# A change to a kernel

A Trainium2 kernel in raw Bass. Each change is traced through the code before it is run; then its result is given, and at the end why.

## The inputs

From the reference program:

~~~python
D_MODEL = 1024
BATCH = 1
SEQ = 512
DEPTH = 1
CHUNK = 64
N_LEFT_CHUNKS = 8
BAND = (N_LEFT_CHUNKS + 1) * CHUNK
A_HEADS = 8
A_HEAD_DIM = 64
A_WIDTH = A_HEADS * A_HEAD_DIM
REL_CLIP = 256
B_HEADS = 8
B_HEAD_DIM = 64
B_WIDTH = B_HEADS * B_HEAD_DIM
IDX_HEADS = 8
IDX_DIM = 32
TOPK_MAX = 256
Q_BLOCK = 128
ROPE_THETA = 500000.0
ROT_DIM_B = B_HEAD_DIM // 4
ROT_DIM_IDX = IDX_DIM // 4
EPS = 1e-6
NEG = -1e30
SPLIT_SIZES = (
    A_WIDTH, A_WIDTH, A_WIDTH, A_WIDTH,
    B_WIDTH, B_HEAD_DIM, B_HEAD_DIM, B_WIDTH,
    IDX_HEADS * IDX_DIM, IDX_DIM, IDX_HEADS,
    D_MODEL, D_MODEL,
)
IN_WIDTH = sum(SPLIT_SIZES)
DEPTH_2 = 2
N_MIXERS = 2
N_A_LAYERS = (DEPTH_2 + 1) // 2
N_B_LAYERS = DEPTH_2 // 2
HG_HEADS = 6
HG_KDIM = 128
HG_VDIM = 128
HG_CHUNK = 64
HG_F = HG_HEADS * HG_KDIM
HG_V = HG_HEADS * HG_VDIM
MLA_HEADS = 6
MLA_Q_LORA = 384
MLA_KV_LORA = 256
MLA_NOPE = 128
MLA_ROPE = 64
MLA_QK = MLA_NOPE + MLA_ROPE
MLA_VDIM = 128
ROPE_THETA_2 = 10000.0
MIX_W = 768
def setup_inputs(seed=0):
    out = dict(first_inputs(seed))
    for name, value in second_inputs(seed + 1).items():
        if name != "x":
            out[name + "_2"] = value
    return out
def setup_inputs(seed=0):
    import zlib
    import numpy as np
    out = dict(_drawn_inputs(seed))
    spreads = {}
    factors = {'norm_gain': 3.452,
     'b_merge': 8.0,
     'rel_bias': 5.569,
     'mix_norm_g_2': 3.402,
     'ffn_norm_g_2': 2.84,
     'mem_norm_g_2': 8.0,
     'mem_q_norm_g_2': 8.0,
     'mem_k_norm_g_2': 8.0,
     'conv_b_2': 2.913,
     'hg_lb_logits_2': 2.902,
     'hg_out_norm_g_2': 4.622,
     'mla_qa_norm_g_2': 8.0,
     'mla_kva_norm_g_2': 8.0,
     'mla_q_norm_g_2': 8.0,
     'mla_k_norm_g_2': 8.0}
    for name, (base, spread) in spreads.items():
        noise = np.random.default_rng([zlib.crc32(name.encode()), seed]).standard_normal(out[name].shape)
        drawn = base * np.exp(spread * noise) if base else spread * noise
        out[name] = __import__('jax').numpy.asarray(drawn.astype(out[name].dtype))
    for name, factor in factors.items():
        out[name] = (out[name] * factor).astype(out[name].dtype)
    return out
~~~

## The kernel

This version passes the check below. Parts that the changes do not touch are left out, as marked.

~~~python
import itertools
from contextlib import ExitStack
import numpy as np
import concourse.bass as bass
from concourse import mybir
F32 = mybir.dt.float32
F32R = mybir.dt.float32r
I32 = mybir.dt.int32
I8 = mybir.dt.int8
ALU = mybir.AluOpType
ACT = mybir.ActivationFunctionType
P = 128
# ... lines 13 to 22 left out
DH = 64
NHEAD = 8
IDXH = 8
IDXD = 32
# ... lines 27 to 44 left out
class Job:
    def __init__(self, slabs, banks, kts, empties):
        self.slabs, self.banks, self.kts, self.empties = slabs, banks, kts, empties
        self.done = slabs[-1] + 1
    def bank(self, t=0):
        return PLACE[self.banks[t]]
def plan_stream():
    jobs, emptied, place, before, n, u, at_ = {}, [], [], [], 0, 0, 0
# ... lines 53 to 58 left out
        for _ in range(nbank):
# ... lines 60 to 67 left out
    for k in ("vbiw", "iq0", "iq1", "ikb"):
# ... lines 69 to 135 left out
JOBS, EMPTIED, PLACE, BEFORE, NSLAB = plan_stream()
# ... lines 137 to 176 left out
def build(nc, stream, xt_in, memt_in, pars, convp, consts, rope_tabs, toep, masks8, resets, cz_in, pos_in, out):
    with ExitStack() as ctx:
        BASE = 16512
        KB = 1024
        def at(name, shape, kb, dt=F32):
            return nc.alloc_sbuf_tensor_at(name, shape, dt, offset=BASE + int(kb * KB))
# ... lines 183 to 210 left out
        QA = at("QA", [P, 4, TOK], A0 + 0)
# ... lines 212 to 217 left out
        IQ = at("IQ", [P, 2, TOK], A0 + 48)
        IK = at("IK", [P, TOK], A0 + 52)
        COSI = at("COSI", [P, TOK], A0 + 54)
        SINI = at("SINI", [P, TOK], A0 + 56)
# ... lines 222 to 229 left out
        IXT = at("IXT", [P, 4, TOK], A0 + 71)
        IQT, IKT, KBTT = IXT[:, 0:2, :], IXT[0:IDXD, 2, :], IXT[0:DH, 3, :]
# ... lines 232 to 290 left out
        QRS = [at(f"QRS{h}", [P, TOK], A0 + kb, F32R) for h, kb in enumerate((38, 40, 42, 84, 86, 70))]
# ... lines 292 to 294 left out
        QMS1 = [at(f"QMS1{p}", [P, 2, TOK], kb, F32R) for p, kb in enumerate((28, 44))]
# ... lines 296 to 301 left out
        HALF = [slice(0, DH), slice(DH, P)]
# ... lines 303 to 340 left out
        slab_used = sem("slab_used")
# ... lines 342 to 348 left out
        tabs_in = sem("tabs_in")
# ... lines 350 to 402 left out
        iq_turned = [sem(f"iq_turned{i}") for i in range(2)]
        ik_turned = sem("ik_turned")
# ... lines 405 to 462 left out
        dve_chain = sem("dve_chain")
# ... lines 464 to 481 left out
        def flipped(s):
            if s["kind"] == "m0":
                return TB[:, :].rearrange("p (e w) -> p e w", e=2), PT[:, 0, :].rearrange("p (e w) -> p e w", e=2)
            pt = (PT2 if s["kind"] in "ab" else PT3) if s["g"] // 2 % 2 else PT
            return DBS[:, 0:2, 0:s["w"]], pt[:, :, 0:s["w"]]
        def steps_a():
            for p in range(4):
                for i in range(NT):
                    for e in range(2):
                        r = slice(DH * e, DH * e + DH)
# ... lines 492 to 494 left out
                        yield dict(qk=[(q, key_high(p, e)[:, 0:w]), (q, key_low(p, e)[:, 0:w])], w=w,
# ... lines 496 to 498 left out
                                   kind="a", grp=p)
        def steps_b():
            for p in range(4):
                for i in range(NT):
                    for e in range(2):
                        r, h = slice(DH * e, DH * e + DH), 2 * p + e
# ... lines 505 to 507 left out
                        yield dict(qk=[(q, KBH[:, 0:w]), (q, KBL[:, 0:w])], w=w,
# ... lines 509 to 511 left out
                                   kind="b", grp=p)
        def steps_m(l):
            for p in range(2):
                for i in range(NT):
                    for e in range(2):
                        r = slice(DH * e, DH * e + DH)
# ... lines 518 to 521 left out
                        yield dict(rq=RQM[:, c:c + 1], both=RQM[:, c - e:c - e + 2], qk=qk, w=MEM,
# ... lines 523 to 525 left out
                                   kind=f"m{l}", grp=p)
        def steps_l():
            for j in range(0, MLH, 2):
                for i in range(NT):
                    for e in range(2):
# ... lines 531 to 533 left out
                        yield dict(rq=HR[:, GROUPS["qn"][0] % 2, c, :],
# ... lines 535 to 540 left out
                                   kind="l", grp=h)
# ... lines 542 to 550 left out
        for name, it in (("ab", list(steps_a()) + list(steps_b())), ("m0", list(steps_m(0))),
                         ("lm", list(steps_lm()))):
            for s in it:
                s["g"], s["group"] = g, GROUP0[s["kind"]] + s["grp"]
                s["score"] = SCORE[name][g % 2]
                if s["kind"] == "m1":
                    s["score"] = DB[2][:, MEM * (g % 2):MEM * (g % 2) + MEM]
                earlier = [r["g"] for r in it if r.get("g", g) < g - g % 2 and (name != "lm" or r["kind"] == s["kind"])]
# ... lines 559 to 561 left out
            for s in it:
                if name == "lm":
                    s["left"] = {3: 12, 5: 15}.get(s["grp"], 0) if s["kind"] == "l" else 13 * s["grp"]
# ... lines 565 to 570 left out
        def _(sp):
# ... lines 572 to 578 left out
            for i, t in enumerate((COSI, SINI, COSB, SINB)):
                sp.dma_start(t[:, :], rope_tabs[i]).then_inc(tabs_in, 16)
            sp.dma_start(CZ[:, :], cz_in).then_inc(tabs_in, 16)
            sp.dma_start(CW[:, :, :, :], convp).then_inc(tabs_in, 16)
# ... lines 583 to 585 left out
            def turn(out, src, step, half, done):
                for at_ in range(0, src.shape[0], step):
                    for a, b in ((at_, at_ + half), (at_ + half, at_)):
                        sp.dma_start(out[a:a + half], src[b:b + half]).then_inc(done, 16)
# ... lines 590 to 593 left out
            turn(IQT[:, 0, :], IQ[:, 0, :], IDXD, IDXD // 8, iq_turned[0])
            sp.wait_ge(ik_made, 1)
            turn(IKT, IK[0:IDXD, :], IDXD, IDXD // 8, ik_turned)
            sp.wait_ge(act_emptied, EMPTIED[JOBS["iq1"].banks[0]][1])
            turn(IQT[:, 1, :], IQ[:, 1, :], IDXD, IDXD // 8, iq_turned[1])
            sp.wait_ge(act_emptied, EMPTIED[JOBS["ikb"].banks[0]][1])
# ... lines 600 to 613 left out
        def _(pool):
# ... lines 615 to 632 left out
            def low_in_halves(n):
                a, b = slice(0, SLAB // 2), slice(SLAB // 2, SLAB)
# ... lines 635 to 644 left out
            def query_rest(p):
                pool.wait_ge(qa_high, p + 1)
                nc.gpsimd.tensor_tensor(QAL[:, p, :], QA[:, p, :], QS[:, 2 * p, :].bitcast(F32),
# ... lines 648 to 652 left out
            n = JOBS["qa3"].done
# ... lines 654 to 667 left out
            lows(n, JOBS["za7"].done + SPLIT)
            lows(JOBS["za7"].done + SPLIT, HALVED[2])
# ... lines 670 to 712 left out
            lows(JOBS["uv1"].done + SPLIT, NSLAB)
        @block.tensor
        def _(pe):
# ... lines 716 to 723 left out
            def feature_tiles(name, hi, lo, n=TOK, xready=None, inputs=None):
# ... lines 725 to 728 left out
                for k in range(job.kts):
                    sl = job.slabs[k // 8]
                    s, c = sl % SPLIT, slice(P * (k % 8), P * (k % 8) + P)
# ... lines 732 to 742 left out
                    if k % 8 == 7 or k == job.kts - 1:
                        last.then_inc(slab_used, 1)
# ... lines 745 to 748 left out
            def packed_tiles(name, operands, part=None):
# ... lines 750 to 753 left out
                for a, (hi, lo) in enumerate(operands):
                    wait_empty(job.banks[a])
                    o = DB[job.bank(a)][:, :]
                    for k in range(job.kts):
                        i = a * job.kts + k
                        c = slice(P * i, P * i + P)
# ... lines 760 to 762 left out
                    if a == len(operands) - 1:
                        last.then_inc(slab_used, 1)
# ... lines 765 to 770 left out
            def token_tiles(name, hi, lo, n, tiles=NT, xready=None, part=None):
                job = JOBS[name]
                per = job.kts // len(job.slabs)
                for j, sl in enumerate(job.slabs):
                    s = sl % SPLIT
                    for kk in range(per):
# ... lines 777 to 783 left out
                        for t in range(tiles):
# ... lines 785 to 787 left out
                            c, ts = slice(n * kk, n * kk + n), slice(P * t, P * t + P)
# ... lines 789 to 793 left out
                        if kk == per - 1:
                            last.then_inc(slab_used, 1)
# ... lines 796 to 823 left out
            def attention(seg, banks_read, beside=None, pieces=lambda k: 2 * (k >= 2), third=(), turned=()):
                n, twos, late = len(seg), seg[0][0]["kind"] == "a", seg[0][0]["kind"] == "m1"
# ... lines 826 to 837 left out
                for k in range(n + 3 + late):
                    if k < n:
                        pair = seg[k]
# ... lines 841 to 846 left out
                        if pair[0]["kind"] == "a" and k == 0:
                            pe.wait_ge(qa_in, 48)
                            pe.wait_ge(ka_in, 32)
                        if pair[0]["kind"] == "b" and pair[0]["first"]:
                            pe.wait_ge(kb_low, 1)
                            pe.wait_ge(qs_low, 2 * pair[0]["grp"] + 2)
                        if pair[0]["kind"] == "m1":
                            pe.wait_ge(mk_low, 4)
                            pe.wait_ge(qm_low, 4)
                        if pair[0]["kind"] == "l" and pair[0]["first"]:
# ... lines 857 to 859 left out
                        for a, s in ([(a, s) for s in pair for a in parts] if pair[0]["kind"] == "m1" else itertools.product(parts, pair)):
# ... lines 861 to 865 left out
                    if twos and k >= 4 and k % 2 == 0:
                        values_of(seg[k - 4])
                    if late and k >= 4:
                        values_of(seg[k - 4])
                    if k >= 3 and not late and not (twos and k % 2):
                        values_of(seg[k - 3])
                    if 2 <= k < n + 2:
                        pair = seg[k - 2]
# ... lines 874 to 904 left out
            def head_spread(name, bank_=None):
# ... lines 906 to 912 left out
                if group == "mk":
                    c = slice(MEM * (q % 2), MEM * (q % 2) + MEM)
# ... lines 915 to 931 left out
            feature_job("ikb", xh, xl)
            pe.wait_ge(vb_turned, 2)
            feature_job("qa0", xh, xl)
# ... lines 935 to 938 left out
            for i in range(1, NT):
                for four in range(IDXH // 4):
# ... lines 941 to 943 left out
                        pe.wait_ge(irelu_done, n)
                    for h in range(4):
                        r = slice(IDXD * h, IDXD * h + IDXD)
                        mm(LOGIT[h][:, 0:P * (i + 1)], IQ[r, four, P * i:P * i + P], IK[r, 0:P * (i + 1)],
                           start=True, stop=True).then_inc(ilog_done, 1)
                        n += 1
                    feature_job(fill[n // 4 - 1], xh, xl)
            token_job("va", xh, xl, 512, part=va_part)
            for g in ("qb", "ga", "gb"):
                for k in range(4):
                    feature_job(f"{g}{k}", xh, xl)
            pe.wait_ge(irelu_done, n)
            pe.wait_ge(*emptied("ka3", dve_emptied))
            pe.wait_ge(*emptied("va"))
            gates = itertools.chain(*(feature_tiles(k, xh, xl) for k in [f"za{k}" for k in range(KD)] + ["zb0"]))
            attention(segments["ab"], [], gates, lambda k: 2 if k < 32 else 1, turned=[emptied("gb3"), (roped, 8)])
            assert JOBS["zb0"].bank() == JOBS["za6"].bank()
            for k in range(KD):
                for _ in feature_tiles(f"zb{k}", xh, xl) if k else gates:
                    pass
                if k == 0:
                    pe.wait_ge(o_out, 8)
                packed_job(f"pab{k}", [(lambda j: YAH[:, j, :], lambda j: YAL[:, j, :]),
                                       (lambda j: YBH[:, j, :], lambda j: YBL[:, j, :])])
            pe.drain().then_inc(arena_free, 1)
            for k in range(KD):
                feature_job(f"o1_{k}", lambda j: MH[:, j, :], lambda j: ML[:, j, :],
                            inputs=(lambda j: (zb_used, j + 1)) if k == 0 else None)
                if k == 0:
                    norm_sum(1, MEM)
                if k == 2:
                    norm_spread(1, MEM)
            def memory_halves(l):
                return lambda j: MXH[:, j, MEM * l:MEM * l + MEM], lambda j: MXL[:, j, MEM * l:MEM * l + MEM]
            for k in range(2):
                feature_job(f"mk0{k}", *memory_halves(0), n=MEM, xready=XLB[1])
            for k, _ in enumerate(token_tiles("mv0", *memory_halves(0), MEM, tiles=2)):
                if k == 3:
                    norm_sum(2)
                    norm_sum(3)
            for k in range(2):
                feature_job(f"mk1{k}", *memory_halves(1), n=MEM, xready=XLB[1] + KD)
            for k, _ in enumerate(token_tiles("mv1", *memory_halves(1), MEM, tiles=2)):
                if k == 3:
                    pe.wait_ge(std_done, 4)
                    for a in range(2):
                        head_sum("mk", a)
            pe.drain().then_inc(arena_free, 1)
            norm_spread(2)
            norm_spread(3)
            feature_job("qm00", xh, xl, inputs=lambda j: emptied(f"o1_{j}", dve_emptied))
            for a in range(2, 4):
                head_sum("mk", a)
            feature_job("qm01", xh, xl)
            for k in range(HG):
                feature_job(f"hf{k}", xh, xl)
                if k == 0:
                    for a in range(4):
                        head_spread(f"mk{a // 2}{a % 2}")
                if k == 1:
                    for a in range(2):
                        head_sum("qm0", a)
            for k in range(HG):
                feature_job(f"hq{k}", xh, xl)
# ... lines 1008 to 1014 stand in the diff
                    pe.wait_ge(lv_cp, n - 1)
                o = SC[n % 2]
                pe.wait_ge(lv_w, 10 * h + 1 if l == 7 else n + 1)
                for t in range(NT):
                    c = slice(P * t, P * t + P)
                    if l == 0:
                        row = HALF[t % 2]
                        last = mm(o[row, DH * (t // 2):DH * (t // 2) + DH], PB[:, n % 3, P * t:P * t + DH],
                                  PB[:, n % 3, P * t + DH:P * t + P], start=True, stop=True)
                    elif l < 7:
                        later = PB[:, n % 3, c].rearrange("p (n s m) -> p n s m", s=2, m=LEVELS[l])[:, :, 1, :]
                        last = mm(o[:, DH * t:DH * t + DH], PB[:, n % 3, c], later, start=True, stop=True)
                    elif l == 7:
                        last = mm(o[:, c], HK[:, h, c], HQ[:, h, c], start=True, stop=True)
                if l == 8:
                    for a, (j, i) in enumerate(((0, 1), (1, 2), (2, 3))):
                        mm(o[:, P * a:P * a + P], KX[:, P * j:P * j + P], QX[:, P * i:P * i + P], start=True, stop=True)
                    last = mm(o[:, 3 * P:4 * P], KX2[:, 0, :], QX[:, 2 * P:3 * P], start=True, stop=True)
                if l == 9:
                    mm(o[:, 0:P], KX2[:, 1, :], QX[:, 3 * P:4 * P], start=True, stop=True)
                    last = mm(o[:, P:2 * P], KX2[:, 2, :], QX[:, 3 * P:4 * P], start=True, stop=True)
                last.then_inc(lv_mm, 1)
            def own_tile(h):
                pe.wait_ge(lv_cp, 10 * h + 8)
                if h:
                    pe.wait_ge(ho_out, h)
                else:
                    pe.wait_ge(o_out, 10)
                if h >= 4:
                    pe.wait_ge(hs_done, HEADS[f"ho{h - 4}"][0] + 1)
                for i in range(NT):
                    mm(OB[:, P * i:P * i + P], HV[:, i, P * h:P * h + P], PT[:, h % 2, P * i:P * i + P],
                       start=(i == 0), stop=False)
            def other_tiles(h, first, end):
                pe.wait_ge(lv_cp, 10 * h + (9 if end == 4 else 10))
                for (j, i), a in CROSSED.items():
                    if first <= a < end:
                        last = mm(OB[:, P * i:P * i + P], HV[:, j, P * h:P * h + P], AX[:, a, :], start=False, stop=(a == 5))
                return last
            def output_ready(j):
                return (hs_done, HEADS[f"ho{WO0[j]}"][0] + 1) if WO0[j] < HG else (o_out, WO0[j] + 3)
            first, second = (feature_tiles(f"wo0{k}", lambda j: YH[:, WO0[j], :],
                                           lambda j: YL[:, YLSLOT[WO0[j]], :] if WO0[j] < HG else YLM[:, WO0[j] - HG, :],
                                           inputs=output_ready) for k in range(2))
            def output_spread(a):
                pe.wait_ge(*((ho_out, 4), (ho_out, 5), emptied("hg4", dve_emptied), (lv_cp, 59), (lv_cp, 60), (ho_out, 6))[a])
                head_spread(f"ho{a}", HOUT[a])
            pe.wait_ge(pt_done, segments["m0"][-1][0]["g"] // 2 + 1)
            gate = feature_tiles("hg0", xh, xl)
            for _ in range(2):
                next(gate)
            level(0, 0)
            for h in range(HG):
                tiles = GATE_AT.get(h, [1, 2, 3, 4, 5, 7, 7, 8])
                for l in range(10):
                    if l:
                        level(h, l)
                    if h and l == 6:
                        if h == 1:
                            pe.wait_ge(*emptied("hg0", dve_emptied))
                        if h == 4:
                            pe.wait_ge(hs_std, HEADS["ho2"][0] + 1)
                        head_sum(*(("hoa", h - 1) if h <= 3 else ("hob", h - 4)))
                    if (h, l) in SPREAD_AT:
# ... lines 1079 to 1108 left out
            def tail(l, hi, lo, ni, inputs, jobs=range(KD)):
# ... lines 1110 to 1121 left out
                with pe.Fori(1, FF // 2) as it:
                    for j in range(4):
# ... lines 1124 to 1126 left out
                        for k in range(KD):
                            c = slice(P * k, P * k + P)
# ... lines 1129 to 1132 left out
                        last.then_inc(slab_used, 1)
# ... lines 1134 to 1136 left out
                with pe.Fori(0, KD // 4) as it:
                    for j in range(4):
                        pe.wait_ge(dve_emptied, it * 4 + (d0 + j))
                        o = DB[j][:, :]
                        for k in range(FF):
                            sl = s0 + 3 * j + k // 8
                            s, c = sl % SPLIT, slice(P * (k % 8), P * (k % 8) + P)
# ... lines 1144 to 1150 left out
                            if k % 8 == 7 or k == FF - 1:
                                last.then_inc(slab_used, 1)
# ... lines 1153 to 1236 left out
        def _(act):
            A = nc.scalar.activation
            split_next = [0]
            def high(n, turn=0, turns=0):
                if n >= SPLIT:
                    act.wait_ge(slab_used, turn * turns + (n - SPLIT + 1))
# ... lines 1243 to 1248 left out
            def split_past(name):
                while split_next[0] < JOBS[name].done + SPLIT:
# ... lines 1251 to 1256 left out
            def job_ready(name):
                split_past(name)
                act.wait_ge(slab_used, JOBS[name].done)
            def evac(name, dst, func=ACT.Copy, t=0, width=TOK, **kw):
                job_ready(name)
# ... lines 1262 to 1302 left out
                  bias=col("eps", eps)).then_inc(hs_std, len(names))
            def attention(seg, after=None, ending=None, outputs=False):
                n = len(seg)
                def high_out(pair):
                    for s in pair:
                        if s["last"]:
                            act.wait_ge(pv_done, s["g"] // 2 + 1)
                            A(YH1[:, s["grp"] + 6 * (s["kind"] == "m1"), :], s["bank"][:, :], ACT.Copy).then_inc(o_high, 1)
                for k in range(n + 1):
                    if k == n and ending is not None:
                        ending()
                    if k < n:
                        for s in seg[k]:
                            g = s["g"]
                            act.wait_ge(bm_done, g + 1)
                            if g >= 4:
                                act.wait_ge(tr_done, g // 2 - 1)
                            A(PROB[g % 4][:, 0:s["w"]], SHIFT[g % 4][:, 0:s["w"]], ACT.Exp, scale=s.get("rq", -1.0),
                              bias=ST[:, g % 4:g % 4 + 1], accum_out=ST[:, 8 + g % 4:9 + g % 4]).then_inc(exp_done, 1)
                            if after is not None:
                                after(s)
                    if k >= 1:
                        s = seg[k - 1][0]
                        act.wait_ge(tr_done, s["g"] // 2 + 1)
                        left = s["g"] // 2 - (s["kind"] != "m0")
                        if left > 0:
                            act.wait_ge(pv_done, left)
                        tb, pt = flipped(s)
                        A(pt, tb, ACT.Copy).then_inc(pt_done, 1)
                    if outputs and k >= 3:
                        high_out(seg[k - 3])
                if outputs:
                    high_out(seg[n - 2])
                    high_out(seg[n - 1])
            act.dma_start(PAR[:, :], pars).then_inc(pars_in, 16)
            for k in range(1, KD, 2):
                act.dma_start(X[:, k, :], xt_in[k]).then_inc(x_in[k], 16)
            act.wait_ge(one_set, 1)
            A(ST[:, 30:31], ST[:, 31:32], ACT.Sqrt)
            high(0)
            act.wait_ge(pars_in, 16)
            for k in range(KD):
                act.wait_ge(x_in[k], 16)
                A(XH[:, k, :], X[:, k, :], ACT.Identity, scale=col("norm_gain", k)).then_inc(xh_done, 1)
            high(1)
            split_next[0] = SPLIT
            norm_squares(0, lambda k: X[:, k, :], lambda k: None, tiles=range(4))
            split_past("vbiw")
            norm_squares(0, lambda k: X[:, k, :], lambda k: None, tiles=(4, 5))
            split_past("iq0")
            norm_squares(0, lambda k: X[:, k, :], lambda k: None, tiles=(6, 7))
            job_ready("vbiw")
            act.wait_ge(acc_done, ACC[0] + KD - 1)
            A(SQ[0:72, 1, :], DB[JOBS["vbiw"].bank()][0:72, :], ACT.Copy).then_inc(act_emptied, 1)
            norm_std(0)
            evac("iq0", IQ[:, 0, :])
            split_past("iq1")
            act.wait_ge(lb_e, 1)
            A(LBC[:, 0:18], LBC[:, 0:18], ACT.Exp).then_inc(lb_e, 1)
            act.wait_ge(vb_turned, 1)
            turned = TB[:, :].rearrange("p (t n) -> p t n", n=P)
            act.wait_ge(col_ready, 1)
            for t in range(NT):
                A(IW[:, t, :], turned[:, t, DH:DH + IDXH], ACT.Identity, scale=ST[:, 20 + t:21 + t])
# ... lines 1367 to 1373 stand in the diff
            split_past("ikb")
            split_past("qa0")
            act.wait_ge(roped, 2)
            for a in range(1, P // IDXD):
                A(IK[IDXD * a:IDXD * a + IDXD, :], IK[0:IDXD, :], ACT.Copy).then_inc(ik_spread, 1)
            def first_query_high(p):
                act.wait_ge(dve_emptied, EMPTIED[JOBS[f"qa{p}"].banks[0]][1])
                A(QS[:, 2 * p, :], QA[:, p, :], ACT.Copy).then_inc(qa_high, 1)
            def first_key_high(p):
                act.wait_ge(dve_emptied, EMPTIED[JOBS[f"ka{p}"].banks[0]][1])
                A(key_high(p, 0), KA[:, p, :], ACT.Copy).then_inc(ka_high, 1)
            def rows_to(out, src, done):
                act.dma_start(out.bitcast(F32), src.bitcast(F32)).then_inc(done, 16)
            low_half, high_half = HALF
            even, odd = slice(0, NHEAD, 2), slice(1, NHEAD, 2)
            split_past("qa0")
            split_past("qa1")
            act.wait_ge(xl_done, KD)
            n = 0
            for i in range(1, NT):
                w = P * (i + 1)
                for h in range(IDXH):
                    act.wait_ge(ilog_done, n + 1)
                    if n >= 4:
                        act.wait_ge(iacc_done, n - 3)
                    A(RELU[n % 4][:, 0:w], LOGIT[n % 4][:, 0:w], ACT.Relu).then_inc(irelu_done, 1)
                    n += 1
                    if n in (8, 12):
                        first_query_high(n // 2 - 4)
                        first_query_high(n // 2 - 3)
                    if n == 12:
                        act.wait_ge(qa_high, 4)
                        rows_to(QS[high_half, odd, :], QS[high_half, even, :], qa_in)
                    if n == 24:
                        act.wait_ge(qa_low, 4)
                        act.wait_ge(qa_in, 16)
                        rows_to(QS[low_half, odd, :], QAL[high_half, :, :], qa_in)
                        rows_to(QS[high_half, even, :], QAL[low_half, :, :], qa_in)
                    if n in (4, 8):
                        split_past(f"qa{n // 4 + 1}")
                    elif n % 4 == 0:
                        split_past(f"ka{n // 4 - 3}")
            act.wait_ge(roped, 4)
            for p in range(2):
                act.dma_start(TP[:, p, :, :], toep[p]).then_inc(toep_in[p], 16)
            A(KBT[DH:P, :], KBT[0:DH, :], ACT.Copy).then_inc(kb_spread, 1)
            act.wait_ge(kb_spread, 1)
            A(KBH[:, :], KBT[:, :], ACT.Copy).then_inc(kb_high, 1)
            act.wait_ge(qa_in, 48)
            for p in KEY_ORDER[:2]:
                first_key_high(p)
            while split_next[0] < JOBS["va"].done + SPLIT - 1:
                if split_next[0] == JOBS["va"].done:
                    act.wait_ge(ka_low, 2)
                    for p in KEY_ORDER[2:]:
                        first_key_high(p)
                high(split_next[0])
                split_next[0] += 1
            for t in range(NT):
                if t < NT - 1:
                    act.wait_ge(va_part, t + 1)
                else:
                    split_past("va")
                A(VA[:, t, :], DB[JOBS["va"].bank(t)][:, :], ACT.Identity, scale=NR[:, t, :]).then_inc(act_emptied, 1)
# ... lines 1438 to 1466 left out
            def next_bias(s):
                done, at_ = divmod(s["g"] // 2 - 5, 4)
                if s is segments["ab"][s["g"] // 2][0] and at_ == 0 and done >= 0:
                    scaled_evac(f"za{done}", ZA[:, done, :], ACT.Identity, bias=col("bm0", done))
                if s["kind"] == "a" and s["last"]:
                    query_high(s["grp"])
                if s["kind"] == "a" and s["last"] and s["grp"] < 2:
# ... lines 1474 to 1505 left out
            def memory_values(l):
                job_ready(f"mv{l}")
# ... lines 1508 to 1559 left out
            def next_slab(s):
# ... lines 1561 to 1565 left out
                if s["g"] % 2 and k == 3:
                    act.wait_ge(slab_used, JOBS["hv0"].done)
# ... lines 1568 to 1576 left out
            act.wait_ge(slab_used, JOBS["hv1"].done)
# ... lines 1578 to 1664 left out
            def latent_high(name, hi, gain, sq):
                job_ready(name)
# ... lines 1667 to 1673 left out
            job_ready("kpe")
# ... lines 1675 to 1715 left out
            for k in range(3):
                job_ready(f"uqr{k // 2}")
# ... lines 1718 to 1745 left out
            def head_values(k):
                act.wait_ge(slab_used, JOBS[f"uv{k}"].done)
# ... lines 1748 to 1764 left out
        def _(dve):
# ... lines 1766 to 1783 left out
            def first_scaled(name):
                dve.wait_ge(slab_used, JOBS[name].done)
                b = DB[JOBS[name].bank()]
                V.tensor_tensor(b, b, ROOT0[:, :], ALU.mult).then_inc(xscaled, 1)
            def first_out(name, dst, scale=1.0):
                dve.wait_ge(slab_used, JOBS[name].done)
                V.scalar_tensor_tensor(dst, DB[JOBS[name].bank()], scale, ROOT0[:, :], ALU.mult, ALU.mult).then_inc(dve_emptied, 1)
# ... lines 1791 to 1797 left out
            def rope(r, x, cos, sin, turned, ready, rows=slice(0, P)):
                dve.wait_ge(*ready)
                if r:
                    dve.wait_ge(roped, r)
                link(V.tensor_tensor(TMP[rows, 0, :], turned, sin, ALU.mult))
                link(V.tensor_tensor(x, x, cos, ALU.mult))
                V.tensor_tensor(x, x, TMP[rows, 0, :], ALU.add).then_inc(roped, 1)
# ... lines 1805 to 1818 left out
            def head_copy(group, a, dst):
                g, names, m, nt = GROUPS[group]
                w = m * nt
                c = slice(w * a, w * a + w)
# ... lines 1823 to 1826 left out
                dve.wait_ge(hs_rb, q - q % 2 + 2 if name[:2] == "mk" else q + 1)
                if name[:2] == "mk":
                    return (SC[1], OB)[q // 2][:, MEM * (q % 2):MEM * (q % 2) + MEM]
                return (SC[1], OB)[q % 2][:, 0:n]
            def group_out(s):
                dve.wait_ge(pv_done, s["g"] // 2 + 1)
                p, src = s["grp"], s["bank"][:, :]
                if s["kind"] in "ab":
                    gate, hi, lo = (GA, YAH, YAL) if s["kind"] == "a" else (GB, YBH, YBL)
                    t = p
                    link(V.tensor_tensor(TMP[:, 0, :], src, gate[:, p, :], ALU.mult))
                    src = TMP[:, 0, :]
                    yield
                elif s["kind"] == "m0":
                    hi, lo, t = YH, YL, 6 + p
                else:
                    t = p + 6 * (s["kind"] == "m1")
                    dve.wait_ge(o_high, LATENT_OUT[t] - 10)
                    V.tensor_tensor(YL1[:, t, :], src, YH1[:, t, :].bitcast(F32), ALU.subtract).then_inc(o_out, 1)
                    return
                link(V.tensor_copy(hi[:, t, :], src))
                yield
                low = YLM[:, p, :] if s["kind"] == "m0" else lo[:, t, :]
                V.tensor_tensor(low, src, hi[:, t, :].bitcast(F32), ALU.subtract).then_inc(o_out, 1)
                if src is not s["bank"]:
                    dve.wait_ge(o_out, s["group"] + 1)
            def attention(seg, beside=None, keep=False, between=None):
                n, leaving = len(seg), []
                def normalise(pair):
                    for s in pair:
                        g = s["g"]
                        dve.wait_ge(exp_done, g + 1)
                        V.reciprocal(ST[:, 16 + g % 4:17 + g % 4], ST[:, 8 + g % 4:9 + g % 4]).then_inc(sums_done, 1)
                    for s in pair:
                        g, p = s["g"], PROB[s["g"] % 4][:, 0:s["w"]]
                        dve.wait_ge(sums_done, g + 1)
                        V.tensor_scalar(p, p, ST[:, 16 + g % 4:17 + g % 4], None, ALU.mult).then_inc(nrm_done, 1)
                late = seg[0][0]["kind"] == "m1"
                for k in range(n + 4 + late):
                    for _ in range(4 if beside is not None and k >= 2 else 0):
                        next(beside, None)
                    if 2 <= k < n + 2:
                        normalise(seg[k - 2])
                    if k < n:
                        for s in seg[k]:
                            g = s["g"]
                            if s["kind"] == "a" and s["first"]:
                                dve.wait_ge(toep_in[s["grp"] % 2], 16 * (1 + s["grp"] // 2))
                            dve.wait_ge(qk_done, seg[k][1]["g"] + 1 if s["kind"] == "m1" else g + 1)
                            if g >= 4:
                                dve.wait_ge(exp_done, g - 3)
                            least = ST[:, g % 4:g % 4 + 1]
                            last = V.tensor_tensor_reduce(out=SHIFT[g % 4][:, 0:s["w"]], in0=s["score"][:, 0:s["w"]], in1=s["bias"],
                                                          scale=-1.0, scalar=3.0e38, op0=ALU.add, op1=ALU.min, accum_out=least)
                            last.then_inc(score_read if "rq" in s else bm_done, 1)
                        if "rq" in s:
                            dve.wait_ge(score_read, s["g"] + 1 - SCALED0)
                            least = ST[:, s["g"] % 4 - 1:s["g"] % 4 + 1]
                            V.scalar_tensor_tensor(least, least, -1.0, s["both"], ALU.mult, ALU.mult).then_inc(bm_done, 2)
                    if between is not None and k <= n:
                        between(k)
                    if k >= 4 + late:
                        leaving += [group_out(s) for s in seg[k - 4 - late] if s["last"]]
                    if keep and k == n + 3:
# ... lines 1891 to 1897 stand in the diff
                    for _ in group:
                        pass
                dve.wait_ge(tr_done, seg[-1][0]["g"] // 2 + 1)
                return itertools.chain(*leaving)
            V.memset(ST[:, 31:32], 1.0).then_inc(one_set, 1)
            V.memset(PT[:, 0, :], 0.0).then_inc(zeros_set, 1)
            a, b = slice(0, SLAB // 2), slice(SLAB // 2, SLAB)
            dve.wait_ge(hi_half, 1)
            V.tensor_tensor(WL[:, 0, a], RAW[:, 0, a], WH[:, 0, a].bitcast(F32), ALU.subtract).then_inc(lo_half, 1)
            dve.wait_ge(hi_done, 1)
            V.tensor_tensor(WL[:, 0, b], RAW[:, 0, b], WH[:, 0, b].bitcast(F32), ALU.subtract).then_inc(lo_done, 1)
            dve.wait_ge(pars_in, 16)
            for k in range(KD):
                dve.wait_ge(x_in[k], 16)
                dve.wait_ge(xh_done, k + 1)
                V.scalar_tensor_tensor(XL[:, k, :], X[:, k, :], col("norm_gain", k), XH[:, k, :].bitcast(F32), ALU.mult,
                                       ALU.subtract).then_inc(xl_done, 1)
            for k in range(1, KD):
                add_square(0, k)
            dve.wait_ge(std_done, 1)
            norm_root(0)
            c0 = COLS["lb"][0]
            lg = [PAR[:, c0 + HG * j:c0 + HG * j + HG] for j in range(3)]
            mx, lb, om = LBC[:, 18:24], LBC[:, 24:30], LBC[:, 30:36]
            link(V.tensor_tensor(mx, lg[0], lg[1], ALU.max))
            link(V.tensor_tensor(mx, mx, lg[2], ALU.max))
            for j in range(2):
                link(V.tensor_tensor(LBC[:, 6 * j:6 * j + 6], lg[j], mx, ALU.subtract))
# ... lines 1926 to 1934 stand in the diff
            link(V.reciprocal(mx, mx))
            link(V.tensor_tensor(lb, LBC[:, 0:6], mx, ALU.mult))
            link(V.tensor_scalar(om, lb, -1.0, 1.0, ALU.mult, ALU.add))
            c1, c2 = COLS["final_gain"][0], COLS["mix0"][0]
            link(V.tensor_tensor(GAINQK, col("qn"), col("kn"), ALU.mult))
            for l in range(2):
# ... lines 1941 to 1950 stand in the diff
            n, off = 0, 0
            for i in range(1, NT):
                w = P * (i + 1)
                sc = MB[:, off:off + w]
                for h in range(IDXH):
                    dve.wait_ge(irelu_done, n + 1)
                    wt = IW[:, i, h:h + 1]
                    if h == 0:
                        V.tensor_scalar(sc, RELU[n % 4][:, 0:w], wt, None, ALU.mult).then_inc(iacc_done, 1)
                    else:
                        dve.wait_ge(iacc_done, n)
                        V.scalar_tensor_tensor(sc, RELU[n % 4][:, 0:w], wt, sc, ALU.mult, ALU.add).then_inc(iacc_done, 1)
                    n += 1
                    if n in (4, 8):
                        first_out(f"qa{n // 4 + 1}", QA[:, n // 4 + 1, :], DH ** -0.5)
                    elif n % 4 == 0:
                        first_out(f"ka{n // 4 - 3}", KA[:, n // 4 - 3, :])
                off += w
            dve.wait_ge(iacc_done, n)
            def selection():
                off = 0
                for i in range(1, NT):
                    w = P * (i + 1)
                    sc = MB[:, off:off + w]
                    link(V.memset(MB[0:CHUNK, off + w - CHUNK:off + w], BARRED))
                    for _ in range(TOPK // 8):
                        link(V.max(MX8[:, :], sc))
                        link(V.match_replace(sc, MX8[:, :], sc, TAKEN))
                        yield
                    link(V.tensor_scalar(sc, sc, 0.5 * (TAKEN + BARRED), NEG, ALU.is_gt, ALU.mult))
                    off += w
            chosen = selection()
            for _ in range(40):
                next(chosen)
            for k in range(8):
                first_scaled(SCALED[k])
                if 2 <= k < 6:
                    rope(2 + k, QB[:, k - 2, :], COSB[:, :], SINB[:, :], QBT[:, k - 2, :], (qb_turned, 16 * 4))
                for _ in range(3 if k < 2 else KD if k == 6 else 0):
                    next(chosen, None)
            def gates_scaled(k):
                if k and k % 4 == 0:
                    first_scaled(f"za{k // 4 - 1}")
                if k == 0:
                    dve.wait_ge(kb_high, 1)
                    V.tensor_tensor(KBL[:, :], KBT[:, :], KBH[:, :].bitcast(F32), ALU.subtract).then_inc(kb_low, 1)
                p, e = k // 4 - 1, k % 4 - 1
                if 0 <= p < 4 and 0 <= e < 2:
                    h = 2 * p + e
                    dve.wait_ge(qs_high, h + 1)
                    V.tensor_tensor(QS[HALF[1 - e], h, :], QB[HALF[e], p, :], QS[HALF[e], h, :].bitcast(F32),
                                    ALU.subtract).then_inc(qs_low, 1)
            attention(segments["ab"], between=gates_scaled)
            dve.wait_ge(o_out, 8)
            for k in range(KD):
                first_scaled(f"zb{k}")
                j = JOBS[f"pab{k}"]
                dve.wait_ge(slab_used, j.done)
                dve.wait_ge(za_gate, k + 1)
                V.tensor_tensor(TMP[:, 0, :], DB[j.bank()][:, :], ZA[:, k, :], ALU.mult).then_inc(dve_emptied, 1)
                dve.wait_ge(act_emptied, EMPTIED[JOBS[f"zb{k}"].banks[0]][1])
                V.tensor_tensor(TMP[:, 1, :], DB[j.bank(1)][:, :], SQ[:, k % 2, :], ALU.mult).then_inc(dve_emptied, 1)
                dve.wait_ge(dve_emptied, EMPTIED[j.banks[1]][1])
                link(V.tensor_tensor(TMP[:, 0, :], TMP[:, 0, :], TMP[:, 1, :], ALU.add))
                split_out(MH[:, k, :], ML[:, k, :], TMP[:, 0, :], zb_used)
# ... lines 2016 to 2021 left out
            for k in range(KD):
                j = JOBS[f"o1_{k}"]
                dve.wait_ge(slab_used, j.done)
                V.tensor_tensor(DB[j.bank()], DB[j.bank()], X[:, k, :], ALU.add).then_inc(sum_made, 1)
                for a in range(3 * k, min(3 * k + 3, 2 * KD)):
                    l, t = a // KD, a % KD
                    c = slice(MEM * l, MEM * l + MEM)
# ... lines 2029 to 2044 left out
            def memory_keys(l):
                for k in range(2):
                    j = JOBS[f"mk{l}{k}"]
                    dve.wait_ge(slab_used, j.done)
# ... lines 2049 to 2071 left out
            def root_scaled(name):
                dve.wait_ge(slab_used, JOBS[name].done)
# ... lines 2074 to 2242 left out
            def tail(l, ni, gain):
                link(V.memset(SC[1][:, :], 0.0))
                for k in range(KD):
                    j = JOBS[f"wo{l}{k}"]
                    dve.wait_ge(slab_used, j.done)
# ... lines 2248 to 2258 left out
                with dve.Fori(0, FF // 2) as it:
                    for jj in range(2):
                        pair = it * 2 + (base + jj)
                        for e, dst in ((0, SB), (1, PB)):
                            j = 2 * jj + e
                            dve.wait_ge(slab_used, it * 4 + (s0 + j + 1))
# ... lines 2265 to 2287 left out
                with dve.Fori(0, KD // 4) as it:
                    for j in range(4):
                        dve.wait_ge(slab_used, it * 12 + (s0 + 3 * j + 3))
# ... lines 2291 to 2352 left out
            rope(8, KPR[:, :], COSM[:, :], SINM[:, :], TB[:, :], (rot_done, 1))
# ... lines 2354 to 2371 left out
            rope(9, QR[:, 0, :], COSM[:, :], SINM[:, :], TB[:, :], (rot_done, 2))
# ... lines 2373 to 2382 left out
            rope(10, QR[:, 1, :], COSM[:, :], SINM[:, :], TB[:, :], (rot_done, 3))
            keys(0, 1)
            rope_low(0)
            rope(11, QR[:, 2, :], COSM[:, :], SINM[:, :], TB[:, :], (rot_done, 4))
# ... lines 2387 to 2402 left out
def host_layout(inputs):
# ... lines 2404 to 2407 left out
    qa, ka, va, ga, qb, kb, vb, gb, iq, ik, iw, za, zb = (w_in[:, o[i]:o[i + 1]] for i in range(13))
# ... lines 2409 to 2430 left out
    feature("ikb", np.concatenate([kb, ik, np.zeros((D, P - DH - IDXD), np.float32)], 1))
# ... lines 2432 to 2509 left out
    consts = np.stack([np.eye(P, dtype=np.float32), np.ones((P, P), np.float32),
                       (part // DH == free // DH).astype(np.float32), rotation(DH, 16, 1.0), rotation(IDXD, 8, 1.0),
# ... lines 2512 to 2522 left out
    rope_tabs = np.stack([*rope_table(IDXD, 8), *rope_table(DH, 16)])
# ... lines 2524 to 2534 left out
    return dict(stream=stream, xt=xt, memt=memt, pars=pars, convp=convp, consts=consts, rope=rope_tabs,
                toep=toep, masks8=masks8, resets=resets, cz=cz, pos=f["positions_2"][0].astype(np.int32))
def kernel(**inputs):
# ... lines 2538 to 2541 left out
    for name, a in host_layout(inputs).items():
        a = np.ascontiguousarray(a)
        arrays[f"in_{name}_dram"] = a
        args.append(nc.dram_tensor(f"in_{name}_dram", a.shape, mybir.dt.from_np(a.dtype), kind="ExternalInput").ap())
    out = nc.dram_tensor("out_dram", (KD, P, TOK), F32, kind="ExternalOutput").ap()
# ... lines 2547 to 2550 left out
~~~

## The check

Each version is built for the chip and then run in the instruction-level simulator with its race detector on. The run must end, and the outputs must be finite and agree with the reference within bounds. A version can fail by a data race, a semaphore race, a deadlock, NaN or inf, wrong values, a read of memory that it has not written, or a refusal by the build. The simulator fills memory that was never written with NaN and refuses most reads of bytes that still belong to an earlier tile. The race detector takes semaphore waits and drains, with what follows from them, as order. Queue order serves between TensorE's matmuls and transposes, except in the row-tile case below; on another engine it does not order a compute instruction's write after an earlier compute instruction's read, whatever the distance. It also counts as data races, when nothing orders them, two engines on one PSUM bank and 32-partition quadrant, reads included; two matmuls from different row tiles of one tiling mode into one bank and quadrant; and two Pool instructions in which different Q7 cores both read or both write the same 16 partitions, the cores being counted from each operand's start partition. A wait on an engine's compute instruction covers its earlier compute instructions. Most reads of SBUF or PSUM bytes last written under another tensor's name are refused, padding included.

## Change 1, to the kernel above

~~~diff
--- before.py
+++ after.py
@@ -1008,7 +1008,7 @@
             pe.wait_ge(qm0_low, 4)
             pe.wait_ge(mk0_low, 4)
             attention(segments["m0"], [], itertools.chain(*(token_tiles(f"hv{k}", xh, xl, 384) for k in range(2))),
-                      lambda k: (0, 2, 2, 2, 2, 2, 2, 1, 1, 1, 1)[k])
+                      lambda k: (1, 1, 2, 2, 2, 2, 2, 1, 1, 1, 1)[k])
             def level(h, l):
                 n = 10 * h + l
                 if n >= 2:
@@ -1367,7 +1367,7 @@
                 last = A(VB[:, t, :], turned[:, t, 0:DH], ACT.Identity, scale=NR[:, t, :])
             last.then_inc(vb_turned, 1)
             evac("iq1", IQ[:, 1, :])
-            job_ready("ikb")
+            act.wait_ge(slab_used, JOBS["ikb"].done)
             both = DB[JOBS["ikb"].bank()]
             A(IK[0:IDXD, :], both[DH:DH + IDXD, :], ACT.Copy).then_inc(ik_made, 1)
             A(KBT[0:DH, :], both[0:DH, :], ACT.Copy).then_inc(act_emptied, 1)
@@ -1891,7 +1891,8 @@
                         break
                     while leaving and seg[0][0]["kind"][0] == "m" and next(leaving[0], "left") != "left":
                         pass
-                    for _ in range(6 if seg[0][0]["kind"] == "l" else 2):
+                    ending = seg[0][0]["kind"] == "a" and n <= k < n + 2
+                    for _ in range(0 if ending else 2):
                         if leaving and next(leaving[0], "left") == "left":
                             leaving.pop(0)
                 for group in () if keep else leaving:
@@ -1926,9 +1927,12 @@
             V.tensor_tensor(LBC[:, 12:18], lg[2], mx, ALU.subtract).then_inc(lb_e, 1)
             link(V.tensor_copy(ROOT0[:, :], SC[1][:, :]))
             V.tensor_scalar(ST[:, 20:24], NR[:, :, 0], float(IDXH ** -0.5 * IDXD ** -0.5), None, ALU.mult).then_inc(col_ready, 1)
-            dve.wait_ge(tabs_in, 16 * 6)
             for table in (COSI, SINI, COSB, SINB):
                 link(V.tensor_tensor(table[:, :], table[:, :], ROOT0[:, :], ALU.mult))
+            ik, kb = slice(0, IDXD), slice(0, DH)
+            rope(0, IQ[:, 0, :], COSI[:, :], SINI[:, :], IQT[:, 0, :], (iq_turned[0], 16 * 8))
+            rope(1, IK[ik, :], COSI[ik, :], SINI[ik, :], IKT, (ik_turned, 16 * 2), ik)
+            first_out("qa0", QA[:, 0, :], DH ** -0.5)
             dve.wait_ge(lb_e, 2)
             link(V.tensor_tensor(mx, LBC[:, 0:6], LBC[:, 6:12], ALU.add))
             link(V.tensor_tensor(mx, mx, LBC[:, 12:18], ALU.add))
@@ -1941,10 +1945,6 @@
                 link(V.tensor_tensor(GAINM[l], col(f"mq{l}"), col(f"mk{l}"), ALU.mult))
             link(V.tensor_tensor(GAIN2, PAR[:, c1:c1 + KD], PAR[:, c2:c2 + KD], ALU.mult))
             V.tensor_scalar(mx, om, float(P ** -0.5), None, ALU.mult).then_inc(lb_done, 1)
-            ik, kb = slice(0, IDXD), slice(0, DH)
-            rope(0, IQ[:, 0, :], COSI[:, :], SINI[:, :], IQT[:, 0, :], (iq_turned[0], 16 * 8))
-            rope(1, IK[ik, :], COSI[ik, :], SINI[ik, :], IKT, (ik_turned, 16 * 2), ik)
-            first_out("qa0", QA[:, 0, :], DH ** -0.5)
             rope(2, IQ[:, 1, :], COSI[:, :], SINI[:, :], IQT[:, 1, :], (iq_turned[1], 16 * 8))
             rope(3, KBT[kb, :], COSB[kb, :], SINB[kb, :], KBTT, (kb_turned, 16 * 2), kb)
             first_out("qa1", QA[:, 1, :], DH ** -0.5)
~~~

### Trace

1. The diff in order:
   - PE: the `m0` attention's piece counts change from (0, 2, ...) to (1, 1, ...), which touches `hv0`, its banks and `slab_used`.
   - ACT: `job_ready("ikb")` becomes a bare `act.wait_ge(slab_used, JOBS["ikb"].done)`, so `split_past("ikb")` no longer runs before `ik_made`.
   - DVE attention: the draining rate of `leaving` drops from 6 to 2 for a segment that starts with kind `l`. It becomes 0 at k = n and n+1 when the segment starts with kind `a`.
   - DVE set-up: `dve.wait_ge(tabs_in, 16 * 6)` is removed. `rope(0)`, `rope(1)` and `first_out("qa0")` move ahead of `dve.wait_ge(lb_e, 2)`.
   - The old copies of those three calls are deleted.

2. PE pieces. Cumulative counts were 0, 2, 4, 6, 8, 10, 12, 13, 14, 15, 16. They are now 1, 2, 4, 6, 8 and the same from there. The total stays 16, and each count from k = 1 is unchanged. ACT's `next_slab` waits for `JOBS["hv0"].done` at k = 3, and nothing before that point falls behind. One piece comes earlier, at k = 0; the wait in `token_tiles` for its banks is in left-out lines.

3. ACT `ikb`. Could PE lack the high half of an `ikb` slab? `evac("iq1", ...)` calls `job_ready`, hence `split_past("iq1")`, which splits every slab below `JOBS["iq1"].done + SPLIT`. `ikb` follows `iq1` in the plan list, so its slabs fall inside that bound if SPLIT covers them. SPLIT's value is left out. The deferred `split_past("ikb")` and `split_past("qa0")` still come before the wait on `roped`, so `qa0` gets its slabs.

4. DVE draining. For `l` and `m1`, `group_out` returns without a yield in its branch, so one `next` finishes a group and two calls per trip finish two. For `ab` there are 16 + 16 pairs, so n = 32. The third `b` group ends at pair 27 and enters `leaving` at k = 31; the last ends at pair 31 and enters at k = 35. Skipping k = 32 and 33 delays the third group's remaining steps. Those two trips normalise pairs 30 and 31, which wait on `exp_done` from ACT. Group 1 of `b` entered at k = 27 and takes three `next` calls, two there and one at k = 28, so it is out before the gap. `for group in () if keep else leaving` flushes the rest before PE's `pe.wait_ge(o_out, 8)`. No cycle appears.

5. Moved ropes. `rope(0)` waits for `iq_turned[0]` at 128: SP makes 4 blocks × 2 DMAs × 16 for `IQ[:, 0, :]` after `iq0` is evacuated. `rope(1)` waits for 32 on `ik_turned`, which needs `ik_made`. To reach it, ACT passes `lb_e` ≥ 1 and `col_ready` ≥ 1, both incremented by DVE earlier, and also `vb_turned` and `iq1`. None of these needs DVE's `lb_e` ≥ 2 block. The `roped` order 0, 1, 2, 3 is kept. `mx` is still read after the `lb_e` wait, and no rope writes `LBC`. This closes without a deadlock.

6. The removed wait. SP issues `sp.dma_start(t[:, :], rope_tabs[i]).then_inc(tabs_in, 16)` for `COSI, SINI, COSB, SINB`, then CZ and CW, giving 6 × 16 = 96. DVE now runs `link(V.tensor_tensor(table[:, :], table[:, :], ROOT0[:, :], ALU.mult))` on each of the four. Is there another order from those DMAs to DVE? The printed DVE waits before the loop are `hi_half`, `hi_done`, `pars_in`, `x_in[k]`, `xh_done` and `std_done`, together with the chain of `link`. They count other DMAs or ACT work. `x_in[k]` belongs to transfers of `X`. The Trainium skill's DMA page says DMAs on one queue do not complete in order, and that only the full completion count shows landed data. A finished `X` or `PAR` load proves nothing about `COSI`: SP issues its `X` loads before the table loads, and `PAR` and the other `X` loads are on ACT's queue.

7. Could the moved `iq_turned[0]` wait cover it? It stands inside `rope(0)`, after the table loop, so the four multiplies have already been issued. Even placed earlier, it would count later DMAs only, of 4 partitions each, which run on fewer engines than the table loads. The heads of the DVE and SP blocks are partly left out, but no printed line ties `tabs_in` to DVE. Both the multiply's read and its in-place write of `COSI` thus conflict with the DMA's write.

8. Weighing. The unordered pair exists on every schedule, whatever the real timing, because between a DMA and DVE's compute the detector accepts only semaphore waits and drains, with what follows from them, as order. In practice the tables may well have landed by then, so values could look right, yet the race remains. It is met early, before any attention. The other edits show no fault in the printed lines. The forecast is a data race between the rope-table DMAs and the DVE scaling of `COSI`.

Verdict before the run: it fails with a data race (chance of passing: 6 in 100).

### Result

The version failed with a data race.

~~~text
RaceCondition: Single-core race (core 0)
READ(COSI_80) without proper synchronization with prior op WRITE(COSI_80) that updates tabs_in to 16, but this READ only waited on tabs_in >= 0. The prior op is SDMA packets on HWDGE queue of SP (qSPDynamicHW) engines 0,1,2,3,4,5,6,7,8,9,10,11,12,13,14,15 (#9 on engine 0).
Prior Instruction I-179 :  SP DMACopy out=[dt.float32@COSI_80_set:[[512, 128], [1, 512]]] in=[dt.float32@in_rope_dram_set:[[512, 128], [1, 512]]] queue=qSPDynamicHW mode=Copy oob_is_err=True cce_op=AluOpType.bypass single_packet=False ant_dge_precooked=True  update:S[tabs_in]+=16
Current Instruction I-9739 : DVE TensorTensor out=[dt.float32@COSI_80_set:[[512, 128], [1, 512]]] in=[dt.float32@COSI_80_set:[[512, 128], [1, 512]], dt.float32@ROOT0_109_set:[[512, 128], [1, 512]]] op=AluOpType.mult  update:S[dve_chain]++1
~~~

## Trying a fix

Step 6 of the trace found this fault. The message's write is I-179, the SP copy into COSI_80 that raises tabs_in to 16; its read is I-9739, the DVE multiply by ROOT0_109, which had waited on tabs_in >= 0 only. The repair supplies the full count, 96, before the table loop.

~~~diff
--- before.py
+++ after.py
@@ -1928,4 +1928,5 @@
             link(V.tensor_copy(ROOT0[:, :], SC[1][:, :]))
             V.tensor_scalar(ST[:, 20:24], NR[:, :, 0], float(IDXH ** -0.5 * IDXD ** -0.5), None, ALU.mult).then_inc(col_ready, 1)
+            dve.wait_ge(tabs_in, 16 * 6)
             for table in (COSI, SINI, COSB, SINB):
                 link(V.tensor_tensor(table[:, :], table[:, :], ROOT0[:, :], ALU.mult))
~~~

Six SP transfers raise tabs_in by 16 each, so a wait for 96 covers every table, CZ and CW, whatever order they land in. SP issues them without needing DVE's later work, so no cycle is likely. The risk left is a second fault behind the first: the moved ropes, the deferred split_past for ikb, the earlier hv0 piece at k = 0, or the slower draining of leaving, each resting partly on left-out lines. Chance of passing: 77 in 100.

The patched version passed the check.

The run confirms that waiting for 96 on `tabs_in` before the table loop removes the race, with no second fault behind it; the patched version was not run on a chip. The patch cures the fault. It restores the removed wait at its old place, so that one part of the change is given up, while the moved ropes and the other hunks stay. None of those was tested alone.

## Why change 1 failed

The rule comes from the message and the Trainium skill's DMA page: a compute instruction that reads or writes what a DMA writes needs an order after that DMA, and of the DMA's own completion count only the full value shows that its data has landed. Before the change, `dve.wait_ge(tabs_in, 16 * 6)` gave that order for all four tables, for the reads and the in-place writes alike.

On a chip nothing orders the pair either. A late load would leave a stale operand or overwrite the scaled table, so wrong values are possible; the long DVE work before the loop makes that unlikely (not run).

The trace in hindsight. The forecast was right, for the right cause. Step 6 decided it, and step 7 rightly ruled out `iq_turned[0]`, which is waited on only inside `rope(0)`.

Recounted, these hold: the piece counts sum to 16 both ways, n is 32, and the turns give 4 × 2 × 16 = 128 and 2 × 16 = 32.

Step 2 rested on left-out lines for `token_tiles`, step 3 on the unprinted SPLIT, and step 6 on partly hidden block heads. The message settles the last, with `tabs_in >= 0`. The patched version keeps the moved ropes, the `ikb` wait, the piece counts and the draining rate, and passes, which settles those doubts for the checker.

To carry over. When an edit drops a semaphore wait on DMA loads, find the first reader or in-place writer of each loaded buffer and name another wait that covers that load's full count. A wait on another transfer serves if that transfer was itself issued after a wait for the load's full count; a wait that comes after the access does not serve.
